# A change to a kernel

A Trainium2 kernel in raw Bass. Each change is traced through the code before it is run; then its result is given, and at the end why.

## The inputs

From the reference program:

~~~python
D_MODEL = 1024
BATCH = 1
SEQ = 256
DEPTH = 2
HEAD_DIM = 64
A_HEADS = 4
A_QK = 2 * HEAD_DIM
A_V = 2 * HEAD_DIM
A_W = A_HEADS * A_V
B_GROUPS = ((128, 1), (512, 4), (2048, 16))
B_HEADS = 6
B_QW = len(B_GROUPS) * B_HEADS * HEAD_DIM
B_W = B_HEADS * HEAD_DIM
C_HEADS = 6
C_W = C_HEADS * HEAD_DIM
N_BRANCH = 3
BLOCK = 128
N_BUCKETS = 32
REL_MAX_DIST = 2048
N_BIAS_HEADS = 2 * A_HEADS + len(B_GROUPS) * B_HEADS
D_FF = 2816
N_EXPERTS = 8
TOP_K = 2
D_FF_EXPERT = 3584
N_DENSE = (DEPTH + 1) // 2
N_MOE = DEPTH // 2
EPS = 1e-6
IN_SIZES = (A_HEADS * A_QK, A_HEADS * A_QK, A_W, B_QW, B_QW, B_QW, C_W, C_W, C_W, C_HEADS, N_BRANCH * D_MODEL)
N_IN = sum(IN_SIZES)
kernel_name = 'hybrid_diff_dilated_fox_moe_block'
_drawn_inputs = setup_inputs
def setup_inputs(seed: int = 0) -> dict:
    key = jax.random.key(seed)
    ks = jax.random.split(key, 26)
    def nrm(k, shape, s):
        return jax.random.normal(k, shape, jnp.float32) * s
    D = D_MODEL
    return {
        'x': nrm(ks[0], (BATCH, SEQ, D), 1.0),
        'c': nrm(ks[1], (BATCH, D), 1.0),
        'norm_mix_g': 1.0 + nrm(ks[2], (DEPTH, D), 0.02),
        'norm_ffn_g': 1.0 + nrm(ks[3], (DEPTH, D), 0.02),
        'w_mod': nrm(ks[4], (DEPTH, D, 6 * D), 0.5 * D ** -0.5),
        'b_mod': nrm(ks[5], (DEPTH, 6 * D), 0.02),
        'w_in': nrm(ks[6], (DEPTH, D, N_IN), D ** -0.5),
        'b_forget': 2.0 + nrm(ks[7], (DEPTH, C_HEADS), 0.5),
        'lam_q1': nrm(ks[8], (DEPTH, HEAD_DIM), 0.1),
        'lam_k1': nrm(ks[9], (DEPTH, HEAD_DIM), 0.1),
        'lam_q2': nrm(ks[10], (DEPTH, HEAD_DIM), 0.1),
        'lam_k2': nrm(ks[11], (DEPTH, HEAD_DIM), 0.1),
        'subln_g': 1.0 + nrm(ks[12], (DEPTH, A_V), 0.02),
        'rel_bias': nrm(ks[13], (N_BUCKETS, N_BIAS_HEADS), 0.5),
        'w_br_a': nrm(ks[14], (DEPTH, A_W, D), A_W ** -0.5),
        'w_br_b': nrm(ks[15], (DEPTH, B_W, D), B_W ** -0.5),
        'w_br_c': nrm(ks[16], (DEPTH, C_W, D), C_W ** -0.5),
        'w_out': nrm(ks[17], (DEPTH, D, D), D ** -0.5),
        'w_ff_gate': nrm(ks[18], (N_DENSE, D, D_FF), D ** -0.5),
        'w_ff_up': nrm(ks[19], (N_DENSE, D, D_FF), D ** -0.5),
        'w_ff_down': nrm(ks[20], (N_DENSE, D_FF, D), D_FF ** -0.5),
        'w_router': nrm(ks[21], (N_MOE, D, N_EXPERTS), D ** -0.5),
        'w_exp_gate': nrm(ks[22], (N_MOE, N_EXPERTS, D, D_FF_EXPERT), D ** -0.5),
        'w_exp_up': nrm(ks[23], (N_MOE, N_EXPERTS, D, D_FF_EXPERT), D ** -0.5),
        'w_exp_down': nrm(ks[24], (N_MOE, N_EXPERTS, D_FF_EXPERT, D), D_FF_EXPERT ** -0.5),
        'final_norm_g': 1.0 + nrm(ks[25], (D,), 0.02),
    }
def setup_inputs(seed=0):
    import zlib
    import numpy as np
    out = dict(_drawn_inputs(seed))
    spreads = {}
    factors = {'norm_mix_g': 8.0,
     'norm_ffn_g': 3.878,
     'lam_q1': 5.398,
     'lam_k1': 4.885,
     'lam_q2': 4.981,
     'lam_k2': 5.284,
     'subln_g': 8.0,
     'final_norm_g': 2.809}
    for name, (base, spread) in spreads.items():
        noise = np.random.default_rng([zlib.crc32(name.encode()), seed]).standard_normal(out[name].shape)
        drawn = base * np.exp(spread * noise) if base else spread * noise
        out[name] = __import__('jax').numpy.asarray(drawn.astype(out[name].dtype))
    for name, factor in factors.items():
        out[name] = (out[name] * factor).astype(out[name].dtype)
    return out
~~~

## The kernel

This version passes the check below. Parts that the changes do not touch are left out, as marked.

~~~python
import math
from contextlib import ExitStack
import concourse.bass as bass
import numpy as np
from concourse import mybir
F32 = mybir.dt.float32
F32R = mybir.dt.float32r
I32 = mybir.dt.int32
U32 = mybir.dt.uint32
ALU = mybir.AluOpType
ACT = mybir.ActivationFunctionType
AX_X = mybir.AxisListType.X
P = 128
S = 256
NT = S // P
D = 1024
KB = D // P
DEPTH = 2
HD = 64
A_HEADS, B_HEADS, C_HEADS, GROUPS = 4, 6, 6, ((128, 1), (512, 4), (2048, 16))
G = len(GROUPS)
A_W, B_W, C_W = A_HEADS * 2 * HD, B_HEADS * HD, C_HEADS * HD
QA, KA, VA = 0, A_W, 2 * A_W
QB = 3 * A_W
KBC, VB = QB + G * B_W, QB + 2 * G * B_W
QC = QB + 3 * G * B_W
KC, VC = QC + C_W, QC + 2 * C_W
# ... lines 28 to 33 left out
NE, FE = 8, 3584
EPS = 1e-6
VW = A_W + G * B_W + C_W
OW = (A_W + B_W + C_W) // P
BLOCKED = -1e30
# ... lines 39 to 46 stand in the diff
    dist = S - 1 - np.arange(NJ)
    n = np.maximum(dist, 0)
    exact = N_BUCKETS // 2
    nf = np.maximum(n, 1).astype(np.float32)
    large = exact + (np.log(nf / np.float32(exact)) / np.float32(math.log(REL_MAX_DIST / exact))
                     * np.float32(N_BUCKETS - exact)).astype(np.int32)
    bucket = np.where(n < exact, n, np.minimum(large, N_BUCKETS - 1))
# ... lines 54 to 60 left out
    def __init__(self, src, shape, mod=None):
        self.src, self.shape, self.mod = src, shape, mod
def mixer_ops(l, w):
# ... lines 64 to 66 left out
    def qk(pair):
        if pair < 4:
            cols = [QA + P * pair, KA + P * pair]
        elif pair < 7:
            cols = [base + g * B_W + P * (pair - 4) for base in (QB, KBC) for g in range(G)]
        else:
            cols = [QC + P * (pair - 7), KC + P * (pair - 7)]
# ... lines 74 to 78 left out
        for k0 in range(0, kbs, 2):
# ... lines 80 to 117 left out
    woven, done = [("gain", None, dict(src="norm_ffn_g", l=l))], 0
    if l + 1 < DEPTH:
        todo.insert(len(todo) - 8, ("gain", None, dict(src="norm_mix_g", l=l + 1)))
    last = max(i for i, o in enumerate(ops) if o[0] == "turn_merged") - 8
    for i, o in enumerate(ops):
        woven.append(o)
        if i < last:
            upto = min(len(todo), len(todo) * (i + 1) // (last - 1))
            woven += todo[done:upto]
            done = upto
# ... lines 128 to 131 left out
def mod_ops(l, part, w):
    view = w["w_mod"][l].rearrange("(kb p) n -> p kb n", p=P)
    ops = []
    for kb in range(KB):
# ... lines 136 to 139 left out
class Plan:
# ... lines 141 to 145 left out
        self.bank = [0, 0]
# ... lines 147 to 158 left out
    def unit(self, u):
        u.raw = self.raw_n % R
        u.landed = 16 * (self.raw_n // R + 1)
        u.waits = self.owner[u.raw]
        if u.mod is None:
            u.split = self.split_n
            u.hl = self.split_n % H
            self.split_n += 1
            self.owner[u.raw] = ("split", u.split)
        else:
            u.nth = self.mod_n
            self.mod_n += 1
            self.owner[u.raw] = ("mod", u.nth)
        self.raw_n += 1
    def segment(self, name, ops):
        out = []
        for kind, unit, a in ops:
# ... lines 176 to 236 left out
        for kind, unit, _ in [(None, None, None)] + out:
# ... lines 238 to 253 left out
    return sum(u.mod is None for u in units[:at])
def trunk(nc, x_in, c, norm_mix_g, norm_ffn_g, w_mod, b_mod, w_in, b_forget, lam_q1, lam_k1, lam_q2, lam_k2,
# ... lines 256 to 273 left out
    with ExitStack() as ctx:
        at = [nc.sbuf_base // 32 * 32 + 32]
        def place(name, shape, dt=F32, where=None):
            size = 4 * int(np.prod(shape[1:]))
            size = (size + 31) // 32 * 32
            offset = at[0] if where is None else where
            t = nc.alloc_sbuf_tensor_at(name, shape, dt, offset=offset)
            assert offset + size <= nc.sbuf_usable_end, (name, offset, size)
            if where is None:
                at[0] += size
            return t
# ... lines 285 to 316 left out
        arena = at[0]
# ... lines 318 to 320 left out
        arena2 = at[0]
# ... lines 322 to 324 left out
        arena3 = at[0]
# ... lines 326 to 333 left out
        buck = place("buck", [N_BUCKETS, NJ], where=arena3 + 128)
        block_sb = place("block_sb", [N_BIAS + 1, NJ], where=arena3 + 128 + 4 * NJ)
        vec = place("vec", [N_BIAS + 1, NJ], where=arena3 + 128 + 8 * NJ)
        lamv = place("lamv", [P, DEPTH, 4, HD], where=arena3 + 128 + 12 * NJ)
        lam_junk = place("lam_junk", [P, HD], where=arena3 + 128 + 12 * NJ + 32 * HD)
        silu_g = place("silu_g", [P, 2, S], where=arena3)
        act_t = place("act_t", [P, 2, S], where=arena3 + 8 * S)
# ... lines 341 to 351 stand in the diff
            e_at[0] += (4 * int(np.prod(shape[1:])) + 31) // 32 * 32
            return t
        hh = eplace("hh", [P, NT, D], F32R)
        hl = eplace("hl", [P, NT, D], F32R)
        y_hi = eplace("y_hi", [P, D], F32R)
        y_lo = eplace("y_lo", [P, D], F32R)
        moe = merged
# ... lines 359 to 362 left out
        he_hi = place("he_hi", [P, 4, P], F32R, where=ht_at + 8 * KB * P + 8 * CH)
        he_lo = place("he_lo", [P, 4, P], F32R, where=ht_at + 8 * KB * P + 12 * CH)
        pick = eplace("pick", [P, NT, P], F32R)
        pick_t = eplace("pick_t", [P, NT, P], F32R)
# ... lines 367 to 371 left out
        table = eplace("table", [P, 3, NT, NE + 2])
# ... lines 373 to 376 left out
        ps = ctx.enter_context(nc.psum_tensor("ps", [P, 8, 512], F32))
# ... lines 378 to 381 left out
        def sem(name):
            return ctx.enter_context(nc.semaphore(name))
# ... lines 384 to 453 left out
        e_high = sem("e_high")
        e_low = sem("e_low")
        e_used = sem("e_used")
# ... lines 457 to 460 left out
        e_hlow = sem("e_hlow")
        e_pick = sem("e_pick")
        e_gather = sem("e_gather")
        e_xhigh = sem("e_xhigh")
        e_xlow = sem("e_xlow")
        e_yhigh = sem("e_yhigh")
        e_ylow = sem("e_ylow")
# ... lines 468 to 481 stand in the diff
        tasks = [(p, i) for p in range(10) for i in range(NT)]
        def flat_scores(half):
            return ps[:, 2 + 2 * half:4 + 2 * half, :].rearrange("p b n -> p (b n)")
# ... lines 485 to 491 stand in the diff
            return 3 if 4 <= pair < 7 else 1
        def bias_of(pair, half):
            if pair < 4:
                return 2 * pair + half
# ... lines 496 to 498 left out
        def unit_view(ring, slot, u):
            n, width = u.shape
            return ring[:, slot, 0:n * width].rearrange("p (k n) -> p k n", k=n)
        def by_map(buf, n, i):
            return buf[:, 0:n * S].rearrange("p (m k) -> p m k", m=n)[:, :, 0:(i + 1) * P]
        def dense_slots(k):
            r, s = dense_raw0 + k, dense_split0 + k
# ... lines 506 to 518 stand in the diff
                for kind, u, a, _ in plan.segments[name][1]:
                    if kind == "gain":
                        if a["used"] is not None:
                            sp.wait_ge(misc_read, a["used"])
                        src = gains[a["src"]]
                        src = src[a["l"]] if a["src"] != "final_norm_g" else src
                        sp.dma_start(gain[:], src.partition_broadcast(P)).then_inc(gain_landed, 16)
                    elif u is not None:
                        if u.waits is not None:
                            sp.wait_ge(low_done if u.waits[0] == "split" else mod_used, u.waits[1] + 1)
                        sp.dma_start(unit_view(raw, u.raw, u), u.src).then_inc(raw_landed[u.raw], 16)
            def dense(k, src, nk, it=0):
                slot, _, _, s = dense_slots(k)
                sp.wait_ge(low_done, it * 6 + s - R + 1)
                sp.dma_start(raw[:, slot, :].rearrange("p (k n) -> p k n", k=nk), src)\
                    .then_inc(raw_landed[slot], 16)
# ... lines 535 to 538 left out
            with sp.Fori(0, DENSE_LOOPS) as it:
                for f in range(2):
                    dense(2 + 3 * f, wg[:, :, bass.ds((it * 2 + 1 + f) * P, P)], KB, it)
                    dense(3 + 3 * f, wu[:, :, bass.ds((it * 2 + 1 + f) * P, P)], KB, it)
                    dense(4 + 3 * f, wd[:, bass.ds(it * 2 + f, 1), :], 1, it)
            k = 2 + 6 * DENSE_LOOPS
            dense(k, wg[:, :, (FB - 1) * P:FB * P], KB)
            dense(k + 1, wu[:, :, (FB - 1) * P:FB * P], KB)
            dense(k + 2, wd[:, FB - 2:FB - 1, :], 1)
# ... lines 548 to 571 stand in the diff
            more = sp.value_load(flag[0:1, 0:1], min_val=0, max_val=1)
            with sp.If(more > 0):
                with sp.Fori(0, NE) as e:
                    expert(e, NE * EU)
            sp.wait_ge(out_ready, 1)
            sp.dma_start(out[0].rearrange("(i p) d -> p i d", p=P), x[:]).then_inc(store_done, 16)
            sp.wait_ge(store_done, 16)
        @block.gpsimd
        def _(pool):
# ... lines 581 to 618 left out
            g.memset(pick_t[:].bitcast(F32), 0.0).then_inc(e_consts, 1)
            g.memset(table[:], 0.0).then_inc(e_consts, 1)
            g.memset(moe[:], 0.0).then_inc(e_consts, 1)
        @block.scalar
        def _(act):
# ... lines 624 to 640 left out
            with nc.allow_non_contiguous_dma(reason="a few small parameters"):
                for dst, src in loads:
                    act.dma_start(dst, src).then_inc(consts_landed, 16)
# ... lines 644 to 682 left out
            def high(u):
                act.wait_ge(raw_landed[u.raw], u.landed)
                if u.split >= H:
                    act.wait_ge(units_done, u.split - H + 1)
                A(unit_view(w_hi, u.hl, u), unit_view(raw, u.raw, u), copy).then_inc(high_done, 1)
            def mixer(l):
                first, ops = plan.segments[f"mix{l}"]
# ... lines 690 to 692 left out
                for kind, unit, a, ahead in ops:
# ... lines 694 to 696 left out
                    if kind == "qk":
# ... lines 698 to 700 left out
                        act.wait_ge(units_done, unit.split + 1)
                        A(qkt[:, pair % 2, j, :], ps[:, b, 0:S], copy, scale=HD ** -0.5 if j < 3 else 1.0)\
                            .then_inc(bank_read[b], 1)
                    elif kind == "v" and a["last"]:
                        act.wait_ge(units_done, unit.split + 1)
# ... lines 706 to 708 left out
                    elif kind == "gate" and a["last"]:
                        act.wait_ge(units_done, unit.split + 1)
# ... lines 711 to 722 left out
                    elif kind == "scores":
                        pair, i = tasks[a["t"]]
                        for half in range(2):
                            act.wait_ge(biased, 2 * a["n"] + half + 1)
                            view = by_map(prob[:, half], maps(pair), i)
# ... lines 728 to 742 left out
            def dense_high(k, it=0, used=None):
                slot, hl, before, s = dense_slots(k)
                act.wait_ge(raw_landed[slot], it * 16 + 16 * (before + 1))
                act.wait_ge(units_done, it * 6 + s - H + 1)
                A(w_hi[:, hl, :], raw[:, slot, :], copy).then_inc(high_done, 1)
# ... lines 748 to 758 left out
            def dense():
                dense_high(0)
                dense_high(1)
                with act.Fori(0, DENSE_LOOPS) as it:
                    dense_block(0, 2, it)
                    dense_block(1, 5, it)
                k = 2 + 6 * DENSE_LOOPS
                dense_block(FB - 2, k)
# ... lines 767 to 780 stand in the diff
                    A(xg_hi[:], ps[:, 5:7, :].rearrange("p b (k t) -> p (b k) t", k=4), copy).then_inc(e_xhigh, 1)
                def hidden(count):
                    act.wait_ge(e_turned, count)
# ... lines 784 to 816 stand in the diff
                    expert(e, False)
                act.wait_ge(e_used, (NE + e0) * EU)
                A(y_hi[:], ps[:, 3:5, :].rearrange("p b n -> p (b n)"), copy).then_inc(e_yhigh, 1)
            for kind, _, a, _ in plan.segments["start"][1]:
# ... lines 821 to 850 left out
            for i in range(NT):
                A(moe[:, i, :], x[:, i, :], ACT.Square, accum_out=stat[:, SQ + i:SQ + i + 1]).then_inc(final_sq, 1)
        @block.tensor
        def _(pe):
            mm = pe.matmul
            def product(dst, lhs, rhs, start, stop):
                mm(dst, lhs[0], rhs[0], start=start, stop=False)
                mm(dst, lhs[0], rhs[1], start=False, stop=False)
                return mm(dst, lhs[1], rhs[0], start=False, stop=stop)
# ... lines 860 to 868 left out
            def mixer(l):
                _, ops = plan.segments[f"mix{l}"]
                pe.wait_ge(ht_low, 4 * (3 * l + 1))
                for kind, unit, a, _ in ops:
                    if unit is not None and unit.mod is None:
                        pe.wait_ge(low_done, unit.split + 1)
                        wh, wl = unit_view(w_hi, unit.hl, unit), unit_view(w_lo, unit.hl, unit)
# ... lines 876 to 949 left out
                    elif kind == "turn_probs":
                        pair, i = tasks[a["t"]]
                        for half in range(1 + (pair >= 4)):
# ... lines 953 to 956 left out
                            for m in range(maps(pair)):
                                for kb in range(i + 1):
                                    at_ = (m * (i + 1) + kb) * P
# ... lines 960 to 962 left out
                    elif kind == "values":
# ... lines 964 to 972 left out
                        for half in range(1 + (pair >= 4)):
# ... lines 974 to 976 left out
                            for s_, (m, kb) in enumerate(steps):
# ... lines 978 to 983 left out
                                at_ = (m * (i + 1) + kb) * P
# ... lines 985 to 1000 left out
            def dense():
# ... lines 1002 to 1004 left out
                def up(k, f, it=0):
                    for j in range(2):
                        _, hl, _, s = dense_slots(k + j)
# ... lines 1008 to 1015 left out
                def down(k, f, it=0, stop=False):
                    _, hl, _, s = dense_slots(k)
                    pe.wait_ge(low_done, it * 6 + s + 1)
                    pe.wait_ge(d_low, it * 2 + f + 1)
                    for i in range(NT):
                        for n in range(2):
                            tok = slice(i * P, (i + 1) * P)
                            last = product(ps[:, 2 * i + n, :], (act_hi[:, f % 2, tok], act_lo[:, f % 2, tok]),
                                           (w_hi[:, hl, n * 512:(n + 1) * 512], w_lo[:, hl, n * 512:(n + 1) * 512]),
                                           False, stop)
                    last.then_inc(units_done, 1)
# ... lines 1027 to 1040 left out
            def router():
# ... lines 1042 to 1049 left out
                for i in range(NT):
                    for j in range(i + 1):
                        mm(ps[:, 7, NE * i:NE * (i + 1)], tri[:, j, i * P:(i + 1) * P], route[:, 4, j, :],
                           start=j == 0, stop=j == i)
                for j in range(NT):
                    last = mm(ps[:, 7, 2 * NE:3 * NE], ones[:], route[:, 4, j, :], start=j == 0, stop=j == NT - 1)
# ... lines 1056 to 1069 stand in the diff
                        last.then_inc(e_used, 1)
                def turn_hidden(count):
                    pe.wait_ge(e_prod, count)
# ... lines 1073 to 1087 stand in the diff
                    for part, src, banks in ((0, hh, (5, 6)), (1, hl, (7, 0))):
                        for kb in range(KB):
                            for i in range(NT):
                                last = mm(ps[:, banks[kb // 4], (kb % 4) * P:(kb % 4 + 1) * P],
                                          src[:, i, kb * P:(kb + 1) * P], pick[:, i, :], start=i == 0, stop=i == NT - 1)
                    last.then_inc(e_gather, 1)
                def scatter(count):
# ... lines 1095 to 1133 stand in the diff
                    expert(e)
                scatter(e0 + n + NE + 1)
            pe.wait_ge(consts_landed, 16 * N_LOADS)
            mm(ps[0:N_BIAS + 1, 7, 0:NJ], rel[:], buck[:], start=True, stop=True).then_inc(bias_prod, 1)
# ... lines 1138 to 1166 left out
        def _(dve):
            V = nc.vector
            STT, TT, TS = V.scalar_tensor_tensor, V.tensor_tensor, V.tensor_scalar
            count = [0]
            def step(ins):
                count[0] += 1
                ins.then_inc(dve_step, 1)
                dve.wait_ge(dve_step, count[0])
# ... lines 1175 to 1185 left out
            def modulate(n, a_, b_):
                dve.wait_ge(sq_done, 2 * n + 2)
                rstd(RS, SQ, NT, D)
                for i in range(NT):
                    step(STT(htok[:, i, :], x[:, i, :], stat[:, RS + i:RS + i + 1], a_, ALU.mult, ALU.mult))
                    TT(htok[:, i, :], htok[:, i, :], b_, ALU.add).then_inc(h_ready, 1)
            def turn_low(k, scale=1.0):
                for n in range(4):
                    i, half = n // 2, n % 2
                    dve.wait_ge(ht_high, 4 * k + n + 1)
                    at_ = (slice(None), slice(4 * half, 4 * half + 4), slice(i * P, (i + 1) * P))
                    STT(ht_lo[at_], ps[:, 2 + n, :].rearrange("p (k t) -> p k t", k=4), scale,
                        ht_hi[at_].bitcast(F32), ALU.mult, ALU.subtract).then_inc(ht_low, 1)
            def use(u):
                if u.mod is None:
                    dve.wait_ge(high_done, u.split + 1)
                    TT(unit_view(w_lo, u.hl, u), unit_view(raw, u.raw, u), unit_view(w_hi, u.hl, u).bitcast(F32),
                       ALU.subtract).then_inc(low_done, 1)
# ... lines 1204 to 1211 left out
                STT(acc, raw[:, u.raw, :], cs[:, kb:kb + 1], acc, ALU.mult, ALU.add).then_inc(mod_used, 1)
# ... lines 1213 to 1219 left out
            def mixer(l):
                first, ops = plan.segments[f"mix{l}"]
                for u in first:
                    use(u)
                for kind, unit, a, ahead in ops:
# ... lines 1225 to 1268 left out
                    elif kind == "values":
# ... lines 1270 to 1279 left out
                        else:
                            for half in range(2):
                                cols = slice(half * HD, (half + 1) * HD)
                                ins = TS(o[:, cols], ps[:, 6, cols], stat[:, RDEN + half:RDEN + half + 1], None, ALU.mult)
                                ins.then_inc(o_ready, 1) if half else step(ins)
                    elif kind == "turn_out":
                        _, i = tasks[a["t"]]
                        dve.wait_ge(ot_high, a["n"] + 1)
                        at_ = (slice(None), a["t"] // 2, slice(i * P, (i + 1) * P))
                        TT(ot_lo[at_], ps[:, 7, 0:P], ot_hi[at_].bitcast(F32), ALU.subtract).then_inc(misc_read, 1)
                    elif kind == "lift" and a["last"]:
                        dve.wait_ge(units_done, unit.split + 1)
                        for i in range(NT):
                            cols = slice(a["n"] * 512, (a["n"] + 1) * 512)
                            dve.wait_ge(bank_read[i], a["uses"][i])
                            if a["b"] == 0:
# ... lines 1296 to 1298 left out
                                V.memset(stat[:, 41:42], 0.0).then_inc(merged_done, 1)
                            else:
# ... lines 1301 to 1303 left out
                                TT(merged[:, i, cols], merged[:, i, cols], lifted[:], ALU.add).then_inc(merged_done, 1)
# ... lines 1305 to 1307 left out
                    elif kind == "out" and a["last"]:
                        dve.wait_ge(units_done, unit.split + 1)
                        dve.wait_ge(misc_read, plan.part_ready[l, 1])
                        for i in range(NT):
                            cols = slice(a["n"] * 512, (a["n"] + 1) * 512)
                            TT(lifted[:], ps[:, i, :], G1[:, cols], ALU.mult).then_inc(bank_read[i], 1)
                            dve.wait_ge(bank_read[i], a["uses"][i] + 1)
                            step(TT(x[:, i, cols], x[:, i, cols], lifted[:], ALU.add))
            def dense():
                def low(k, it=0):
                    slot, hl, _, s = dense_slots(k)
                    dve.wait_ge(high_done, it * 6 + s + 1)
                    TT(w_lo[:, hl, :], raw[:, slot, :], w_hi[:, hl, :].bitcast(F32), ALU.subtract).then_inc(low_done, 1)
                def block_(f, k, it=0, more=True):
# ... lines 1322 to 1326 left out
                    TT(act_t[:, b, :], silu_g[:, b, :], ps[:, 6 + b, 0:S], ALU.mult).then_inc(d_prod, 1)
# ... lines 1328 to 1330 left out
                    TT(act_lo[:, b, :], act_t[:, b, :], act_hi[:, b, :].bitcast(F32), ALU.subtract).then_inc(d_low, 1)
# ... lines 1332 to 1341 left out
                for i in range(NT):
                    for n in range(2):
                        cols = slice(n * 512, (n + 1) * 512)
                        step(TT(upd[:], ps[:, 2 * i + n, :], G2[:, cols], ALU.mult))
                        step(TT(x[:, i, cols], x[:, i, cols], upd[:], ALU.add))
            def routing():
# ... lines 1348 to 1355 left out
                TT(route[:, 0, :, 0:1], top_v[:, :, 1:2], top_v[:, :, 0:1], ALU.subtract).then_inc(route_exp_in, 1)
# ... lines 1357 to 1367 left out
                V.tensor_copy(route[:, 4], table[:, 1, :, 1:NE + 1]).then_inc(member_done, 1)
                dve.wait_ge(rank_mm, 1)
                dve.wait_ge(member_done, 1)
                step(TT(table[:, 0, :, 1:NE + 1], ps[:, 7, 0:NT * NE].rearrange("p (i e) -> p i e", i=NT), route[:, 4],
                        ALU.subtract))
                step(V.tensor_reduce(flag_f[:], ps[:, 7, 2 * NE:3 * NE], AX_X, ALU.max))
# ... lines 1374 to 1384 stand in the diff
                    TT(he_lo[:], ps[:, 2, :].rearrange("p (k t) -> p k t", k=4), he_hi[:].bitcast(F32), ALU.subtract)\
                        .then_inc(e_hlow, 1)
                def gathered_low(count):
                    dve.wait_ge(e_xhigh, count)
                    V.tensor_copy(xg_lo[:, 0:4, :], ps[:, 7, :].rearrange("p (k t) -> p k t", k=4)).then_inc(e_xlow_a, 1)
                    V.tensor_copy(xg_lo[:, 4:8, :], ps[:, 0, :].rearrange("p (k t) -> p k t", k=4)).then_inc(e_xlow, 1)
# ... lines 1391 to 1398 left out
                def y_low(count):
                    dve.wait_ge(e_yhigh, count)
                    TT(y_lo[:], ps[:, 3:5, :].rearrange("p b n -> p (b n)"), y_hi[:].bitcast(F32), ALU.subtract)\
                        .then_inc(e_ylow, 1)
                def add_back(e, count):
                    for i in range(NT):
                        for h in range(2):
# ... lines 1406 to 1443 stand in the diff
                expert(0)
                with dve.Fori(1, NE) as e:
# ... lines 1446 to 1451 stand in the diff
            for l in range(DEPTH):
                for k in range(2):
                    V.tensor_tensor_reduce(lam_junk[:], lamv[:, l, 2 * k, :], lamv[:, l, 2 * k + 1, :], 1.0, 0.0,
                                           ALU.mult, ALU.add, lam_s[:, l, k:k + 1]).then_inc(lam_sum, 1)
# ... lines 1456 to 1458 left out
            TT(wf_lo[:], wf[:], wf_hi[:].bitcast(F32), ALU.subtract).then_inc(consts_split_lo, 1)
            TT(wr_lo[:], wr[:], wr_hi[:].bitcast(F32), ALU.subtract).then_inc(consts_split_lo, 1)
# ... lines 1461 to 1465 left out
            first, ops = plan.segments["start"]
# ... lines 1467 to 1477 left out
            V.memset(stat[:, 42:43], 0.0).then_inc(x_ready, 1)
# ... lines 1479 to 1482 left out
            V.memset(stat[:, 42:43], 0.0).then_inc(x_ready, 1)
# ... lines 1484 to 1486 left out
            V.memset(stat[:, 42:43], 0.0).then_inc(x_ready, 1)
# ... lines 1488 to 1491 left out
            TT(hl[:], htok[:], hh[:].bitcast(F32), ALU.subtract).then_inc(hl_done, 1)
# ... lines 1493 to 1523 left out
~~~

## The check

Each version is built for the chip and then run in the instruction-level simulator with its race detector on. The run must end, and the outputs must be finite and agree with the reference within bounds. A version can fail by a data race, a semaphore race, a deadlock, NaN or inf, wrong values, a read of memory that it has not written, or a refusal by the build. The simulator fills memory that was never written with NaN and refuses most reads of bytes that still belong to an earlier tile.

## Change 1, to the kernel above

~~~diff
--- before.py
+++ after.py
@@ -39,8 +39,9 @@
 NJ = 384
 CH = 512
 NC = FE // CH
-UM, UE = 1024, 2048
+UM = 1024
 R, H = 6, 3
+RE, HE = 12, 6
 def lam_init(l):
     return 0.8 - 0.6 * math.exp(-0.3 * l)
 def shape_tables():
@@ -341,11 +342,11 @@
         act_hi = place("act_hi", [P, 2, S], F32R, where=arena3 + 16 * S)
         act_lo = place("act_lo", [P, 2, S], F32R, where=arena3 + 24 * S)
         upd = place("upd", [P, 512], where=arena3 + 32 * S)
-        e_hi = place("e_hi", [P, H, UE], F32R, where=arena)
-        e_lo = place("e_lo", [P, H, UE], F32R, where=arena + 4 * H * UE)
-        assert arena + 8 * H * UE <= arena2
-        e_raw = place("e_raw", [P, R, UE], where=arena3 - 4 * R * UE)
-        assert arena3 - 4 * R * UE >= arena2 + 4 * (NT + 1) * 512
+        e_hi = place("e_hi", [P, HE, UM], F32R, where=arena)
+        e_lo = place("e_lo", [P, HE, UM], F32R, where=arena + 4 * HE * UM)
+        assert arena + 8 * HE * UM <= arena2
+        e_raw = place("e_raw", [P, RE, UM], where=arena3 - 4 * RE * UM)
+        assert arena3 - 4 * RE * UM >= arena2 + 4 * (NT + 1) * 512
         e_at = [arena3]
         def eplace(name, shape, dt=F32):
             t = place(name, shape, dt, where=e_at[0])
@@ -468,14 +469,13 @@
         e_back = sem("e_back")
         e_back_read = sem("e_back_read")
         e_pick_turned = sem("e_pick_turned")
-        e_pick_t = sem("e_pick_t")
         y_cleared = sem("y_cleared")
         store_done = sem("store_done")
         out_ready = sem("out_ready")
         final_sq = sem("final_sq")
         dve_step = sem("dve_step")
         raw_landed = [sem(f"raw_landed{i}") for i in range(R)]
-        e_landed = [sem(f"e_landed{i}") for i in range(R)]
+        e_landed = [sem(f"e_landed{i}") for i in range(RE)]
         mod_start = [[sem(f"mod_start{l}{part}") for part in range(3)] for l in range(DEPTH)]
         bank_read = [sem("bank0_read"), sem("bank1_read")]
         block = ctx.enter_context(nc.Block())
@@ -485,7 +485,8 @@
         def dense_index(f, what):
             return {"gate": 3 * f - (f > 0), "up": 3 * f + (f == 0), "down": 3 * f + 4 - 2 * (f == FB - 1)}[what]
         N_LOADS = 11 + 4 * DEPTH
-        EU = 6 * NC
+        EU = 12 * NC
+        LEAD = 3
         SQ, RS, DEN, NMAX, SS, SR, RDEN, COEF = 0, 2, 4, 6, 8, 10, 12, 14
         SH1, A1, G1, SH2, A2, G2 = [mod[:, k // 2, (k % 2) * D:(k % 2 + 1) * D] for k in range(6)]
         def maps(pair):
@@ -506,13 +507,16 @@
             return r % R, s % H, r // R, s
         def expert_src(e, c, j):
             one = bass.ds(e, 1)
-            if j < 4:
-                view = (w_exp_gate, w_exp_up)[j // 2][0].rearrange("e (kb p) n -> e p kb n", p=P)
-                src = view[one, :, 4 * (j % 2):4 * (j % 2) + 4, bass.ds(c * CH, CH)]
+            if j < 8:
+                view = (w_exp_gate, w_exp_up)[j // 4][0].rearrange("e (kb p) n -> e p kb n", p=P)
+                src = view[one, :, 2 * (j % 4):2 * (j % 4) + 2, bass.ds(c * CH, CH)]
             else:
                 view = w_exp_down[0].rearrange("e (fb p) n -> e p fb n", p=P)
-                src = view[one, :, bass.ds((c - 1) * 4 + 2 * (j - 4), 2), :]
+                src = view[one, :, bass.ds((c - 1) * 4 + j - 8, 1), :]
             return src.rearrange("a p k n -> p (a k) n")
+        BACK = (5, 6, 7, 2)
+        def round_unit(c, j):
+            return c * 12 + (j if isinstance(c, int) and c == 0 else j - 4)
         @block.sync
         def _(sp):
             def load_segment(name):
@@ -548,24 +552,27 @@
             dense(k + 3, wd[:, FB - 1:FB, :], 1)
             load_segment("mix1")
             sp.wait_ge(values_done, len(tasks) * DEPTH)
-            def expert_unit(k, src, wait):
-                slot = k % R
-                if wait is not None:
-                    sp.wait_ge(e_low, wait)
-                sp.dma_start(e_raw[:, slot, :].rearrange("p (k n) -> p k n", k=4 if k % EU < 4 or (k - 4) % 6 < 4 and
-                                                         k % EU < EU - 2 else 2), src).then_inc(e_landed[slot], 16)
-            def expert(e, n0, fresh=False):
+            def expert_unit(e, c, j, base, kind=None):
+                kind = j if kind is None else kind
+                slot = (j if isinstance(c, int) and c == 0 else j - 4) % RE
+                k = e * EU + round_unit(c, j) + base
+                if not isinstance(k, int) or k >= RE:
+                    sp.wait_ge(e_low, k - RE + 1)
+                sp.dma_start(e_raw[:, slot, :].rearrange("p (k n) -> p k n", k=2 if kind < 8 else 1),
+                             expert_src(e, c, kind)).then_inc(e_landed[slot], 16)
+            def expert(e, base):
+                first = isinstance(e, int) and base == 0
+                for j in range(8):
+                    expert_unit(e, 0, j, base)
+                if first:
+                    for j in range(12):
+                        expert_unit(e, 1, j, base)
+                with sp.Fori(1 + first, NC) as c:
+                    for j in range(12):
+                        expert_unit(e, c, j, base)
                 for j in range(4):
-                    expert_unit(j, expert_src(e, 0, j), None if fresh else e * EU + (n0 + j - R + 1))
-                if fresh:
-                    for j in range(6):
-                        expert_unit(4 + j, expert_src(e, 1, j), 5 + j - R if j >= 2 else None)
-                with sp.Fori(1 + fresh, NC) as c:
-                    for j in range(6):
-                        expert_unit(4 + j, expert_src(e, c, j), e * EU + c * 6 + (n0 - 2 + j - R + 1))
-                for j in (4, 5):
-                    expert_unit(EU - 6 + j, expert_src(e, NC, j), e * EU + (n0 + EU - 6 + j - R + 1))
-            expert(0, 0, True)
+                    expert_unit(e, NC, j, base, kind=8 + j)
+            expert(0, 0)
             with sp.Fori(1, NE) as e:
                 expert(e, 0)
             sp.wait_ge(flag_done, 1)
@@ -767,14 +774,14 @@
                 dense_block(FB - 1, k + 3, more=False)
             def experts(n):
                 e0 = n * NE
-                def unit(j, e, c=None):
-                    k = j if c is None else 4 + j
-                    slot, hl = k % R, k % H
-                    rounds = (e + e0) * NC + k // R if c is None else (e + e0) * NC + c + (k // R - 1)
-                    act.wait_ge(e_landed[slot], (rounds + 1) * 16)
-                    done = (e + e0) * EU + k if c is None else (e + e0) * EU + c * 6 + (k - 6)
-                    if not (isinstance(done, int) and done < H):
-                        act.wait_ge(e_used, done - H + 1)
+                def unit(e, c, j):
+                    k = j if isinstance(c, int) and c == 0 else j - 4
+                    slot, hl = k % RE, k % HE
+                    lap = (e + e0) * NC + c - (slot != k)
+                    act.wait_ge(e_landed[slot], (lap + 1) * 16)
+                    done = (e + e0) * EU + round_unit(c, j)
+                    if not isinstance(done, int) or done >= HE:
+                        act.wait_ge(e_used, done - HE + 1)
                     A(e_hi[:, hl, :], e_raw[:, slot, :], copy).then_inc(e_high, 1)
                 def gathered(count):
                     act.wait_ge(e_gather, count)
@@ -784,33 +791,33 @@
                     A(he_hi[:], ps[:, 2, :].rearrange("p (k t) -> p k t", k=4), copy).then_inc(e_hhigh, 1)
                 def expert(e, fresh):
                     done = (e + e0) * EU
-                    unit(0, e)
-                    unit(1, e)
+                    for j in range(5):
+                        unit(e, 0, j)
                     if fresh:
                         act.wait_ge(y_cleared, n + 1)
                     else:
                         act.wait_ge(e_used, done)
                     A(y_hi[:], ps[:, 3:5, :].rearrange("p b n -> p (b n)"), copy).then_inc(e_yhigh, 1)
-                    unit(2, e)
-                    act.wait_ge(e_used, done + 2)
+                    for j in range(5, 8):
+                        unit(e, 0, j)
+                    act.wait_ge(e_used, done + 4)
                     A(silu_e[:], ps[:, 0, :], ACT.Silu).then_inc(e_silu, 1)
-                    unit(3, e)
-                    unit(0, e, 1)
-                    unit(1, e, 1)
+                    for j in range(LEAD):
+                        unit(e, 1, j)
                     with act.Fori(1, NC) as c:
-                        at0 = (e + e0) * EU + c * 6
-                        unit(2, e, c)
-                        act.wait_ge(e_used, at0 + (4 - 6 + 2))
+                        for j in range(LEAD, 9):
+                            unit(e, c, j)
+                        act.wait_ge(e_used, done + round_unit(c, 4))
                         act.wait_ge(e_prod, (e + e0) * NC + c)
                         A(silu_e[:], ps[:, 0, :], ACT.Silu).then_inc(e_silu, 1)
-                        unit(3, e, c)
                         hidden((e + e0) * NC + c)
-                        unit(4, e, c)
-                        unit(5, e, c)
-                        unit(6, e, c)
-                        unit(7, e, c)
+                        for j in range(9, 12):
+                            unit(e, c, j)
+                        for j in range(LEAD):
+                            unit(e, c + 1, j)
+                    unit(e, NC, 3)
+                    hidden((e + e0) * NC + NC)
                     gathered(e + e0 + n + 2)
-                    hidden((e + e0) * NC + NC)
                 gathered(n * (NE + 1) + 1)
                 expert(0, True)
                 with act.Fori(1, NE) as e:
@@ -1056,14 +1063,15 @@
                 last.then_inc(rank_mm, 1)
             def experts(n):
                 e0 = n * NE
-                def split_unit(k, count):
-                    pe.wait_ge(e_low, count + 1)
-                    return e_hi[:, k % H, :], e_lo[:, k % H, :]
-                def hidden(bank, k0, count):
-                    for j in range(2):
-                        wh, wl = split_unit(k0 + j, count + j)
-                        for k in range(4):
-                            kb = 4 * j + k
+                def split_unit(e, c, j):
+                    pe.wait_ge(e_low, (e + e0) * EU + round_unit(c, j) + 1)
+                    hl = (j if isinstance(c, int) and c == 0 else j - 4) % HE
+                    return e_hi[:, hl, :], e_lo[:, hl, :]
+                def hidden(bank, e, c, j0):
+                    for j in range(4):
+                        wh, wl = split_unit(e, c, j0 + j)
+                        for k in range(2):
+                            kb = 2 * j + k
                             last = product(ps[:, bank, :], (xg_hi[:, kb, :], xg_lo[:, kb, :]),
                                            (wh[:, k * CH:(k + 1) * CH], wl[:, k * CH:(k + 1) * CH]),
                                            kb == 0, kb == KB - 1)
@@ -1073,15 +1081,14 @@
                     for j in range(4):
                         last = pe.transpose(ps[:, 2, j * P:(j + 1) * P], h_e[:, j * P:(j + 1) * P], ident[:])
                     last.then_inc(e_turned, 1)
-                def down(k0, count, chunks, stop=False):
-                    pe.wait_ge(e_hlow, chunks)
-                    for j in range(2):
-                        wh, wl = split_unit(k0 + j, count + j)
-                        for f in range(2):
-                            for h in range(2):
-                                cols = slice(f * D + h * 512, f * D + (h + 1) * 512)
-                                last = product(ps[:, 3 + h, :], (he_hi[:, 2 * j + f, :], he_lo[:, 2 * j + f, :]),
-                                               (wh[:, cols], wl[:, cols]), False, stop and j == 1 and f == 1)
+                def down(e, c, j0, stop=False):
+                    pe.wait_ge(e_hlow, (e + e0) * NC + c)
+                    for j in range(4):
+                        wh, wl = split_unit(e, c, j0 + j)
+                        for h in range(2):
+                            cols = slice(h * 512, (h + 1) * 512)
+                            last = product(ps[:, 3 + h, :], (he_hi[:, j, :], he_lo[:, j, :]),
+                                           (wh[:, cols], wl[:, cols]), False, stop and j == 3)
                         last.then_inc(e_used, 1)
                 def gather(count):
                     pe.wait_ge(e_pick, count)
@@ -1095,39 +1102,36 @@
                     pe.wait_ge(e_ylow, count)
                     for i in range(NT):
                         for h in range(2):
-                            k = 2 * i + h
-                            if k >= 2:
-                                pe.wait_ge(e_back_read, (count - 1) * 4 + (k - 1))
-                            mm(ps[:, 5 + h, :], pick_t[:, i, :], y_hi[:, h * 512:(h + 1) * 512], start=True, stop=False)
-                            mm(ps[:, 5 + h, :], pick_t[:, i, :], y_lo[:, h * 512:(h + 1) * 512], start=False, stop=True)\
+                            bank = BACK[2 * i + h]
+                            mm(ps[:, bank, :], pick_t[:, i, :], y_hi[:, h * 512:(h + 1) * 512], start=True, stop=False)
+                            mm(ps[:, bank, :], pick_t[:, i, :], y_lo[:, h * 512:(h + 1) * 512], start=False, stop=True)\
                                 .then_inc(e_back, 1)
-                def turn_pick(count):
+                def turn_pick():
                     for i in range(NT):
                         last = mm(ps[:, 7, i * P:(i + 1) * P], pick[:, i, :], ident_r[:], start=True, stop=True)
                     last.then_inc(e_pick_turned, 1)
                 def expert(e):
-                    done = (e + e0) * EU
                     pe.wait_ge(e_xlow, (e + e0) + n + 1)
-                    hidden(0, 0, done)
+                    hidden(0, e, 0, 0)
                     scatter((e + e0) + n + 1)
                     for h in range(2):
                         mm(ps[:, 3 + h, :], zero_r[:], xg_hi[:, 0:4, :].rearrange("p k t -> p (k t)"), start=True, stop=False)
-                    turn_pick(e)
                     if not (isinstance(e, int) and e + e0 == 0):
                         pe.wait_ge(e_prod, (e + e0) * NC)
-                    hidden(1, 2, done + 2)
+                    hidden(1, e, 0, 4)
+                    pe.wait_ge(e_back_read, ((e + e0) + n + 1) * 4)
+                    turn_pick()
                     with pe.Fori(1, NC) as c:
-                        at_ = (e + e0) * EU + c * 6
                         chunks = (e + e0) * NC + c
                         pe.wait_ge(e_silu, chunks)
-                        hidden(0, 4, at_ - 2)
+                        hidden(0, e, c, 0)
                         turn_hidden(chunks)
-                        hidden(1, 6, at_)
-                        down(8, at_ + 2, chunks)
+                        hidden(1, e, c, 4)
+                        down(e, c, 8)
+                    turn_hidden((e + e0) * NC + NC)
                     pe.wait_ge(e_silu, (e + e0) * NC + NC)
                     gather((e + e0) + n + 2)
-                    turn_hidden((e + e0) * NC + NC)
-                    down(EU - 2, done + EU - 2, (e + e0) * NC + NC, stop=True)
+                    down(e, NC, 0, stop=True)
                 gather(e0 + n + 1)
                 expert(0)
                 with pe.Fori(1, NE) as e:
@@ -1374,11 +1378,10 @@
                 TS(flag[:], flag_f[:], float(P), None, ALU.is_gt).then_inc(flag_done, 1)
             def experts(n):
                 e0 = n * NE
-                def low(j, e, c=None):
-                    k = j if c is None else 4 + j
-                    done = (e + e0) * EU + k if c is None else (e + e0) * EU + c * 6 + (k - 6)
-                    dve.wait_ge(e_high, done + 1)
-                    TT(e_lo[:, k % H, :], e_raw[:, k % R, :], e_hi[:, k % H, :].bitcast(F32), ALU.subtract)\
+                def low(e, c, j):
+                    k = j if isinstance(c, int) and c == 0 else j - 4
+                    dve.wait_ge(e_high, (e + e0) * EU + round_unit(c, j) + 1)
+                    TT(e_lo[:, k % HE, :], e_raw[:, k % RE, :], e_hi[:, k % HE, :].bitcast(F32), ALU.subtract)\
                         .then_inc(e_low, 1)
                 def hidden_low(count):
                     dve.wait_ge(e_hhigh, count)
@@ -1406,38 +1409,39 @@
                             k = 2 * i + h
                             dve.wait_ge(e_back, (count - 1) * 4 + k + 1)
                             cols = slice(h * 512, (h + 1) * 512)
-                            STT(moe[:, i, cols], ps[:, 5 + h, :], table[:, 2, i, bass.ds(e, 1)], moe[:, i, cols],
+                            STT(moe[:, i, cols], ps[:, BACK[k], :], table[:, 2, i, bass.ds(e, 1)], moe[:, i, cols],
                                 ALU.mult, ALU.add).then_inc(e_back_read, 1)
                 def prod(count):
                     dve.wait_ge(e_silu, count)
                     TT(h_e[:], silu_e[:], ps[:, 1, :], ALU.mult).then_inc(e_prod, 1)
                 def expert(e):
                     done = (e + e0) * EU
-                    low(0, e)
-                    low(1, e)
+                    for j in range(5):
+                        low(e, 0, j)
                     y_low((e + e0) + n + 1)
-                    low(2, e)
+                    for j in range(5, 8):
+                        low(e, 0, j)
                     add_back(e, (e + e0) + n + 1)
-                    low(3, e)
+                    for j in range(LEAD):
+                        low(e, 1, j)
+                    dve.wait_ge(e_used, done + 8)
+                    prod((e + e0) * NC + 1)
                     dve.wait_ge(e_pick_turned, (e + e0) + 1)
-                    V.tensor_copy(pick_t[:], ps[:, 7, 0:NT * P].rearrange("p (i t) -> p i t", i=NT)).then_inc(e_pick_t, 1)
+                    V.tensor_copy(pick_t[:], ps[:, 7, 0:NT * P].rearrange("p (i t) -> p i t", i=NT))
                     pick_for(e + 1)
-                    dve.wait_ge(e_used, done + 4)
-                    prod((e + e0) * NC + 1)
-                    low(0, e, 1)
-                    low(1, e, 1)
                     with dve.Fori(1, NC) as c:
-                        low(2, e, c)
-                        low(3, e, c)
+                        for j in range(LEAD, 9):
+                            low(e, c, j)
                         hidden_low((e + e0) * NC + c)
-                        low(4, e, c)
-                        low(5, e, c)
-                        dve.wait_ge(e_used, (e + e0) * EU + c * 6 + 2)
+                        for j in range(9, 12):
+                            low(e, c, j)
+                        dve.wait_ge(e_used, done + round_unit(c, 8))
                         prod((e + e0) * NC + c + 1)
-                        low(6, e, c)
-                        low(7, e, c)
+                        for j in range(LEAD):
+                            low(e, c + 1, j)
+                    low(e, NC, 3)
+                    hidden_low((e + e0) * NC + NC)
                     gathered_low((e + e0) + n + 2)
-                    hidden_low((e + e0) * NC + NC)
                 V.memset(ps[:, 3:5, :], 0.0).then_inc(y_cleared, 1)
                 pick_for(0)
                 gathered_low(e0 + n + 1)
@@ -1446,6 +1450,7 @@
                     expert(e)
                 y_low(e0 + n + NE + 1)
                 add_back(NE, e0 + n + NE + 1)
+                dve.wait_ge(e_back_read, (NE + 1) * 4 * (n + 1))
             dve.wait_ge(consts_landed, 16 * N_LOADS)
             dve.wait_ge(bias_prod, 1)
             TT(vec[:], ps[0:N_BIAS + 1, 7, 0:NJ], block_sb[:], ALU.add).then_inc(misc_read, 1)
~~~

### Trace

1. The hunks in order.
 - Constants: `UE` goes, and `RE, HE = 12, 6` arrive.
 - SBUF: `e_hi`, `e_lo` and `e_raw` become 6, 6 and 12 slots of 1024 floats.
 - Semaphores: `e_pick_t` goes and `e_landed` grows from 6 to 12.
 - `EU = 12 * NC`, `LEAD = 3`, new `expert_src`, `BACK = (5, 6, 7, 2)`, `round_unit`.
 - sync: `expert_unit` and `expert` are rewritten.
 - scalar: `unit` and its order change, and `gathered` moves after the last `hidden`.
 - tensor: `hidden`, `down`, `scatter` and `turn_pick` change, with a new wait on `e_back_read`.
 - vector: `low`, `add_back` and the order of `prod` and `pick_t` change, and there is a final wait on `e_back_read`.

2. Space. `e_hi` takes 6·1024 floats against 3·2048 before, and `e_raw` 12·1024 against 6·2048. Both are equal, and the overlay offsets are the same. The semaphores grow by 5 net; the printed declarations come to roughly a hundred, below the 256 that the Trainium skill gives. This closes.

3. Numbering. NC = 3584/512 = 7, so EU = 84, a multiple of both 12 and 6. `round_unit(0, j)` gives 0..7, `(1, 0..11)` gives 8..19, `(6, 0..11)` gives 68..79, and `(7, 0..3)` gives 80..83. Slots: c=1, j=0 gives −4 % 12 = 8, matching unit 8; c=1, j=4 gives 0, matching unit 12; c=7, j=0 gives 8, and 80 % 12 = 8. The modulo-6 index agrees likewise. The sync, scalar, tensor and vector queues walk the same order.

4. Sources and shapes. Kinds 0..3 are gate and 4..7 up, each with kb pair `2 * (j % 4)`; the tensor side uses `kb = 2 * j + k`, which matches. Kinds 8..11 load one row block `(c - 1) * 4 + j - 8`; `down` multiplies it by `he_hi[:, j, :]`. The last call uses `kind=8 + j` with c=7, so rows 24..27 of 28. The views hold 2·512 or 1·1024 elements, filling the slot. Nothing is out of bounds.

5. Landing counts. `lap = (e + e0) * NC + c - (slot != k)`. For unit 8 (c=1, j=0), k = −4, slot = 8, lap 0, wait 16: first use of slot 8. For unit 12, slot 0 equals k, lap 1, wait 32. For unit 83 (c=7, j=3), slot 11, lap 6. For expert 1, unit 0, lap 7, after seven uses of slot 0. Can two DMAs on one slot overlap and blur the count? The sync queue waits `e_low, k - RE + 1` for every k ≥ 12, and that low follows the earlier landing. Closed. The first pass skips the wait only for k < 12, filling the ring once, over the same bytes as before.

6. First writes to `e_hi`. Five units are now copied before the `y_cleared` wait, 20 KiB where two units took 16. Could an older user of those bytes remain? Scalar first passes `gathered(n * (NE + 1) + 1)`, which waits for a gather that waits on `e_pick`; on the vector queue `pick_for(0)` follows the memset that increments `y_cleared`. So the earlier tensor and vector work is behind that point already. Closed.

7. Reuse of `e_hi` and `e_lo`. Unit u waits `e_used` ≥ u − 5. Increments come once per unit, in unit order: 0..3, 4..7, then for each c hidden 0, hidden 1 and down, and finally 80..83. The Trainium skill states that matmuls start and complete in program order, so the count names exactly the units finished. `e_lo` follows through `e_high`.

8. Deadlock, preamble. Units 0..4 of expert e need `e_used` up to done − 1, supplied by the previous `down(e, NC, 0)`, whose lows are already issued. `y_low` follows five lows, and `scatter` follows units 0..3. Units 5..7 need done..done+2. Units 8..10 need up to done+5, which is unit 4 in `hidden(1, e, 0, 4)`; that call stands before the new `e_back_read` wait. `add_back` needs only `scatter`. So vector reaches `low(e, 1, j)`, then `e_used` done+8, then `prod`. No cycle appears.

9. Deadlock, middle trip c=3. Scalar copies units 35..40; unit 40 needs `e_used` 35, that is units 32..34, whose lows came in the previous trip. It then waits for 36, which needs low 35, the first in this vector trip. `e_prod` c was raised in the previous trip. `turn_hidden` runs on that count, so `hidden` gets `e_turned`. Units 41..43 need 36..38. `prod` waits for 40, reached by `hidden(1, e, c, 4)` without `down`. Units 44..46 need up to 41, the first `down` unit, which has low 40 and `e_hlow`. It proceeds.

10. Last trip and tail. After c=6 scalar has copied units 80..82, then `unit(e, NC, 3)` is 83 and needs 78, inside `down` of c=6. Tensor then runs `turn_hidden(NC)`, `gather`, `down`. Scalar runs `hidden(NC)`, `gathered`; vector runs `hidden_low`, `gathered_low`. The orders agree.

11. Banks 7 and 2 as scatter outputs. Could the gathered half in bank 7 be unread? Vector reads it in `gathered_low`, and tensor waits `e_xlow` at the top of `expert`; for the last scatter, `y_low` follows `gathered_low`. Bank 2 earlier holds the transposed hidden chunk; `down` waits `e_hlow` for it before any later scatter. After scatter, `turn_pick` (bank 7) and the first `turn_hidden` (bank 2) follow `pe.wait_ge(e_back_read, ((e + e0) + n + 1) * 4)`. For e=0, n=0 that is 4; for e=0, n=1 it is 40, the tenth scatter. `gather` overwrites banks 5 and 6 later still, and bank 7 after `e_pick`, issued behind the `pick_t` copy. Bank 0 is guarded by `e_silu`.

12. `pick_t` without an increment. Does tensor read it safely? The next scatter waits `e_ylow`, raised by a later vector instruction. The Trainium skill calls the vector queue strict FIFO. The kernel's `xg_lo[:, 0:4, :]` also has only a later increment, `e_xlow`, waited for by its tensor reader, since no printed line waits on `e_xlow_a`. The overwrite side is guarded by `e_pick_turned`, after the scatter. No printed line still names `e_pick_t` or `UE`; left-out lines cannot be checked.

13. Other buffers. `h_e` is overwritten after `e_used` reaches done + 12c + 4, past `turn_hidden`. `silu_e` waits `e_prod`, and at a new expert through `e_turned`. `he_hi` is rewritten after `e_turned`, whose transposes follow the previous `down`. `moe` read-modify-writes across experts are chained by `e_back_read` to tensor and `e_back` back. The final wait is (8+1)·4 = 36, or 72 in the second round, equal to the STT count.

14. Second round. `base = NE * EU` is 672 on the sync queue and e0 = 8 elsewhere; counts continue. Its `gather` waits `e_pick` 10, issued after the final `e_back_read` wait, so banks 5, 6, 7 and 2 are read by then. PSUM operands stay on tensor, scalar and vector, with fp32 writes.

15. No fault was found. The riskiest new access is scatter's use of banks 7 and 2, closed by `pe.wait_ge(e_back_read, ...)` together with `e_xlow` and `e_hlow`. The residual risk is the dropped increment on `pick_t`. The forecast is a pass.

Verdict before the run: it passes the check (chance of passing: 83 in 100).

### Result

The version passed the check.

## Why change 1 passed

A near version failed with a data race:

~~~text
RaceCondition: Single-core race (core 0)
READ(merged_76) without proper synchronization with prior op WRITE(merged_76) which is DVE instruction #2169, but this READ is only synchronized with DVE instructions through #2168.
[cut]
~~~

From that version to this one:

~~~diff
--- before.py
+++ after.py
@@ -470,5 +470,4 @@
         e_back_read = sem("e_back_read")
         e_pick_turned = sem("e_pick_turned")
-        e_pick_t = sem("e_pick_t")
         y_cleared = sem("y_cleared")
         store_done = sem("store_done")
@@ -1429,5 +1428,5 @@
                     prod((e + e0) * NC + 1)
                     dve.wait_ge(e_pick_turned, (e + e0) + 1)
-                    V.tensor_copy(pick_t[:], ps[:, 7, 0:NT * P].rearrange("p (i t) -> p i t", i=NT)).then_inc(e_pick_t, 1)
+                    V.tensor_copy(pick_t[:], ps[:, 7, 0:NT * P].rearrange("p (i t) -> p i t", i=NT))
                     pick_for(e + 1)
                     with dve.Fori(1, NC) as c:
@@ -1452,4 +1451,5 @@
                 y_low(e0 + n + NE + 1)
                 add_back(NE, e0 + n + NE + 1)
+                dve.wait_ge(e_back_read, (NE + 1) * 4 * (n + 1))
             dve.wait_ge(consts_landed, 16 * N_LOADS)
             dve.wait_ge(bias_prod, 1)
~~~

The weakest place is the end of `experts`. `moe = merged`, and each `STT` of the last `add_back` writes a part of `moe`.

The old `scatter` held its third and fourth matmul pairs behind `pe.wait_ge(e_back_read, (count - 1) * 4 + (k - 1))`: 33 and 34 at count 9. Vector then waited on `e_back`, so the first two of the four last `STT` writes were ordered before whatever followed. The change removes that wait. Its replacement stands inside `expert`, before `turn_pick()`. The last `scatter` has no `turn_pick()` after it, so tensor's highest wait is 32.

What then stays ordered ends at `y_low`, seen through `e_ylow`. This fits the message: likely #2168 is that `y_low`, #2169 the first `STT` of the last `add_back`, and the read a left-out use of `moe`.

`dve.wait_ge(e_back_read, (NE + 1) * 4 * (n + 1))` asks for 36, the exact count of nine `add_back` calls, or 72 after two rounds (second round: not run as far as shown). The rule comes from the message and from the Trainium skill's VectorE page: a read needs proper synchronization, such as a semaphore wait, even behind a write on the same engine. The dropped `e_pick_t` increment had no printed wait.

On a chip. No chip run of this version is shown, and a pass in the simulator leaves that open.

The trace in hindsight. The forecast was right. Step 13 decided it: its "(8+1)·4 = 36" matches nine calls of four `STT`. It did not say that the removed `scatter` wait had protected the first two of the last four writes, nor that only the new final wait now does; step 15 ranked banks 7 and 2 as riskier. Recounted, one count is false: in step 2 the printed declarations give 44 semaphores after the change, not "roughly a hundred", and the total is a guess about left-out lines. Step 6 rests partly on left-out lines for older users of those bytes. The pass settles, for the checker only, the doubt about `pick_t` without its own increment and the left-out uses of `e_pick_t`.

To carry over. When a change removes or moves a wait inside a loop, check what it also ordered after the last trip: each of the last in-place accumulator writes needs a wait that covers it, or an explicit drain, before the next read of its bytes, even on the same vector queue.
